# A change to a kernel

A Trainium2 kernel in raw Bass. Each change is traced through the code before it is run; then its result is given, and at the end why.

## The inputs

From the reference program:

~~~python
D_MODEL = 1024
BATCH = 1
SEQ = 256
DEPTH = 2
HEAD_DIM = 64
MIX_WIDTH = D_MODEL
DIFF_WIDTH = MIX_WIDTH // 2
MOBA_WIDTH = MIX_WIDTH - DIFF_WIDTH
DIFF_HEADS = DIFF_WIDTH // (2 * HEAD_DIM)
DIFF_V_DIM = 2 * HEAD_DIM
MOBA_HEADS = MOBA_WIDTH // HEAD_DIM
PROJ_WIDTH = 3 * DIFF_WIDTH + 3 * MOBA_WIDTH
N_BIAS_HEADS = DIFF_HEADS + MOBA_HEADS
D_FF = ((8 * D_MODEL // 3 + 127) // 128) * 128
CONV_WIDTH = 3
DIFF_Q_BLOCK = 128
MOBA_BLOCK = 256
MOBA_TOPK = 3
MOBA_Q_CHUNK = 64
REL_BUCKETS = 32
REL_MAX_EXACT = REL_BUCKETS // 2
REL_MAX_DISTANCE = 1024
NORM_EPS = 1e-6
GRID_W = 64
CTX_LEN = 256
CONV_W = 1024
CONV_K = 3
N_HEADS = 8
N_KV_HEADS = 2
HEAD_DIM_2 = 128
GROUP = N_HEADS // N_KV_HEADS
Q_BLOCK = 128
ROPE_THETA = 10000.0
ROPE_AXIS_DIM = HEAD_DIM_2 // 2
ROPE_PAIRS = ROPE_AXIS_DIM // 2
ATTN_SCALE = HEAD_DIM_2 ** -0.5
GLA_HEADS = 4
GLA_DK = D_MODEL // 2
GLA_DV = D_MODEL
GLA_DKH = GLA_DK // GLA_HEADS
GLA_DVH = GLA_DV // GLA_HEADS
GLA_RANK = 16
def setup_inputs(seed=0):
    out = dict(first_inputs(seed))
    for name, value in second_inputs(seed + 1).items():
        if name != "x":
            out[name + "_2"] = value
    return out
def setup_inputs(seed=0):
    import zlib
    import numpy as np
    out = dict(_drawn_inputs(seed))
    spreads = {}
    factors = {'qk_norm_g': 3.873,
     'diff_subln_g': 4.694,
     'ln_ffn_g': 3.244,
     'conv_b': 3.219,
     'g_post_2': 16.659,
     'q_norm_g_2': 33.803,
     'k_norm_g_2': 30.843,
     'b_decay_fwd_2': 21.482,
     'b_decay_bwd_2': 8.0,
     'gla_norm_g_2': 32.101,
     'b_gate_2': 8.0}
    for name, (base, spread) in spreads.items():
        noise = np.random.default_rng([zlib.crc32(name.encode()), seed]).standard_normal(out[name].shape)
        drawn = base * np.exp(spread * noise) if base else spread * noise
        out[name] = __import__('jax').numpy.asarray(drawn.astype(out[name].dtype))
    for name, factor in factors.items():
        out[name] = (out[name] * factor).astype(out[name].dtype)
    return out
~~~

## The kernel

This version passes the check below. Parts that the changes do not touch are left out, as marked.

~~~python
import concourse.bass as bass
from concourse import mybir
import math
import numpy as np
F32 = mybir.dt.float32
F32R = mybir.dt.float32r
U8 = mybir.dt.uint8
I32 = mybir.dt.int32
ALU = mybir.AluOpType
ACT = mybir.ActivationFunctionType
AX = mybir.AxisListType
ADD, SUB, MUL, MAX, MIN = ALU.add, ALU.subtract, ALU.mult, ALU.max, ALU.min
EPS = 1e-6
BUCKET_STARTS = list(range(17)) + [21, 27, 35, 46, 59, 77, 99, 128, 166, 216]
# ... lines 15 to 17 left out
for _name, _n in (("ln_attn", 16), ("ln_ffn", 16), ("qkg", 8), ("subg", 2), ("cw", 2 * 3 * 44), ("cb", 88),
                  ("c", 16), ("b_ada", 48), ("g_pre", 16), ("g_post", 16), ("cw2", 48), ("glag", 4),
                  ("b_gate", 48)):
    PCOLS[_name] = _at
# ... lines 22 to 27 stand in the diff
LEVELS = (64, 32, 16, 8, 4, 2, 1)
class Engine:
    def __init__(self, name, sem):
        self.name, self.sem, self.count, self.todo, self.seen, self.n = name, sem, 0, [], {}, 0
    def wait(self, *tokens):
        for t in tokens:
            if t is None:
                continue
            sem, value = t
            key = id(sem)
            if self.seen.get(key, 0) < value:
                self.seen[key] = value
                self.todo.append(lambda e, s=sem, v=value: e.wait_ge(s, v))
    def run(self, fn, after=(), inc=True):
        self.wait(*after)
# ... lines 43 to 49 left out
    def last(self):
        return (self.sem, self.count) if self.count else None
class Dma:
    def __init__(self, sem):
        self.sem, self.count = sem, 0
    def start(self, eng, out, in_, after=()):
        eng.wait(*after)
        self.count += 16
        eng.todo.append(lambda e, o=out, i=in_, s=self.sem: e.dma_start(o, i).then_inc(s, 16))
        return (self.sem, self.count)
def V(ap, *dims, off=0):
    return bass.AP(ap.tensor, ap.offset + off, [list(ap.ap[0])] + [list(d) for d in dims])
def program(nc, order, A, sems, sb, banks, out):
    PE, AC, DV, PO, SP = (Engine(n, sems[n]) for n in ("pe", "act", "dve", "pool", "sp"))
    used = []
    MARKS.clear()
    def act(o, i, func, after=(), scale=1.0, bias=None, accum=None):
        kw = {}
        if bias is not None:
            kw["bias"] = bias
        if accum is not None:
            kw["accum_out"] = accum
        return AC.run(lambda e: e.activation(o, i, func, scale=scale, **kw), after)
    def tt(E, o, a, b, op, after=()):
        return E.run(lambda e: e.tensor_tensor(o, a, b, op), after)
    def ts(E, o, a, s1, s2, op0, op1, after=()):
# ... lines 76 to 78 left out
    def stt(o, a, s, b, op0, op1, after=()):
        return DV.run(lambda e: e.scalar_tensor_tensor(out=o, in0=a, scalar=s, in1=b, op0=op0, op1=op1), after)
    def copy(E, o, i, after=()):
        return E.run(lambda e: e.tensor_copy(o, i), after)
    def red(o, i, op, after=(), negate=None):
        return DV.run(lambda e: e.tensor_reduce(out=o, in_=i, axis=AX.X, op=op, negate=negate), after)
    def mm(o, l, r, start, stop, after=(), inc=False):
        PE.n += l.dtype == F32
        return PE.run(lambda e: e.matmul(o, l, r, start=start, stop=stop), after, inc)
    def tp(o, i, ident, after=(), inc=False):
        return PE.run(lambda e: e.transpose(o, i, ident), after, inc)
    def mark(label):
        MARKS.append((label, PE.n))
    def fence():
        return [e.last() for e in (PE, AC, DV, PO)]
# ... lines 94 to 97 left out
        def get(self):
            for _ in self.ids:
                b = self.ids[self.at % len(self.ids)]
                self.at += 1
                if free[b] is not None:
                    toks, free[b] = free[b], None
                    return b, banks[b], toks
            raise AssertionError("every bank of the ring is held")
# ... lines 106 to 114 left out
    def load_upto(n):
        while order is not None and st["load"] <= n and st["load"] < len(order):
# ... lines 117 to 119 left out
            name, idx, cols, kind = order[u]
# ... lines 121 to 165 left out
        _, _, s, q, _ = ready.pop(u)
# ... lines 167 to 189 left out
    def rsqrt(dst, ss, inv, n, after=()):
# ... lines 191 to 201 left out
    def norm_stats(tiles, junk, DG, after):
# ... lines 203 to 205 left out
        for i, t in enumerate(tiles):
# ... lines 207 to 209 left out
            else:
                DV.wait(*after[i], *prev)
# ... lines 212 to 227 left out
    def norm_T(tiles, junk, DG, ring, gain, after, done, side=(), ahead=0):
        side = iter(side)
        dg = norm_stats(tiles, junk, DG, after)
        for _ in range(ahead):
            next(side, None)
        for _ in norm_products(tiles, DG, dg, ring, gain, after, done):
            next(side, None)
        drain(side)
    def gain_mod(l, s, HV, mode, free_):
        MT, GP = sb["MODT"], sb["GP"]
# ... lines 238 to 254 left out
    def group_T(P, col, hi, lo, n0, n1, after, xh=None, xl=None, hdone=None):
# ... lines 256 to 258 left out
        PE.wait(*after)
        hdone = hdone or {}
        for kt in range(8):
            PE.wait(*hdone.get(kt, ()))
# ... lines 263 to 266 left out
    def group_T_half(P, n, hi, lo, after, part, hdone):
        wh, wl = (a.rearrange("p (k c) -> p k c", k=8) for a in (hi, lo))
        PE.wait(*after)
        for kt in range(4 * part, 4 * part + 4):
            PE.wait(*hdone[kt])
# ... lines 272 to 275 left out
    def group_N_gen(name, g, tiles, ring, hdone, res, xh=None, xl=None, by_tile=False):
# ... lines 277 to 279 left out
        def part(i, t, u, hi, lo):
            wh, wl = (a.rearrange("p (k c) -> p k c", k=2) for a in (hi, lo))
            P = got[i][1]
            PE.wait(*got[i][2])
            s = slice(t * 128, (t + 1) * 128)
            for j in range(2):
                kt = 2 * u + j
                PE.wait(*hdone.get(kt, ()))
# ... lines 288 to 291 left out
        if by_tile:
# ... lines 293 to 295 left out
            for i, t in enumerate(tiles):
                for u, (hi, lo, wt) in enumerate(us):
                    PE.wait(*wt)
# ... lines 299 to 304 left out
        for u in range(4):
            hi, lo, wt = get_w(name, g * 4 + u)
            PE.wait(*wt)
# ... lines 308 to 317 left out
        for _ in g:
            pass
    def weave(main, side, ratio=1, steps=None):
        live = True
        acc = 0.0
        n = 0
        while steps is None or n < steps:
            n += 1
            try:
                next(main)
            except StopIteration:
                break
            acc += ratio
            while live and acc >= 1:
                try:
                    acc -= next(side) or 1
                except StopIteration:
                    live = False
        if live and steps is None:
            drain(side)
# ... lines 338 to 340 left out
    low7 = Ring([0, 1, 2, 3, 4, 5, 6])
# ... lines 342 to 346 left out
    mod_done = {0: [], 1: []}
    def ada_steps():
        MT = sb["MODT"]
        for l in range(1):
            for g in range(6):
                b, P, fr = ada_ring.get()
                for u in range(4):
                    w, _, wt = get_w("w_ada", l * 24 + g * 4 + u, kind="raw")
                    PE.wait(t_cs, *fr, *wt)
# ... lines 356 to 370 left out
                if g == 5:
                    k2 = stt(sb["GP"][:, l, :, :], MT[:, l, 8:16, :], 1.0, V(par("g_pre", l * 8, 8), [1, 8], [0, 2]),
# ... lines 373 to 377 left out
    def ada_dve(ring):
        MT, ACC = sb["MODT"], sb["ACC"]
        F = fence()
        acc_free, turn = [F, F], None
        def end(g, toks):
            for s in range(2):
                b, P, fr = ring.get()
                PE.wait(*fr, *toks)
# ... lines 386 to 398 left out
        for g in range(6):
            last = [None, None]
# ... lines 401 to 419 left out
        k2 = stt(sb["GP"][:, 1, :, :], MT[:, 1, 8:16, :], 1.0, V(par("g_pre", 8, 8), [1, 8], [0, 2]), ADD, MUL, [k])
        mod_done[1] = [k, k2]
        yield
    def fill_ada(groups):
        for _ in range(groups):
            for end in ada:
                yield
                if end:
                    break
    BIAS = sb["BIAS"]
    def bias_strips():
        b, P, fr = hi4.get()
        tk = mm(P[0:12, 0:384], sb["RB"][0:32, 0:12], sb["OH"][0:32, 0:384], True, True, fr + [T_bias_in], inc=True)
# ... lines 433 to 443 left out
    QKT, VN, YN, QKN = sb["QKT"], sb["VN"], sb["YN"], sb["QKN"]
    x_done = [[T_x], [T_x]]
    for l in range(2):
# ... lines 447 to 450 left out
        for j in range(2):
            a0 = (l * 4 + 2 * j) * 64
            k1 = tt(DV, sb["LT"][:, 0:64], lr[:, a0:a0 + 64], lr[:, a0 + 64:a0 + 128], MUL, [T_bias_in, T_x, DV.last()])
            k2 = red(sm[:, j:j + 1], sb["LT"][:, 0:64], ADD, [k1])
            k.append(act(sm[:, 2 + j:3 + j], sm[:, j:j + 1], ACT.Exp, [k2]))
        k1 = tt(DV, sm[:, 4:5], sm[:, 3:4], sm[:, 2:3], SUB, k)
# ... lines 457 to 460 left out
        def gain1(name):
            def f(kt, b, P, tk):
                g = par(name, l * 8 + kt)
                a = act(HH[:, kt, 0:256], P[:, 0:256], ACT.Copy, [tk], scale=g)
                d = stt(HL[:, kt, 0:256], P[:, 0:256], g, HH[:, kt, 0:256].bitcast(F32), MUL, SUB, [a])
                let(b, d)
                return [a, d]
            return f
# ... lines 469 to 475 stand in the diff
        mark(f"b1.{l} qkv")
        qk_done, v_done = {}, {}
        pend = None
        FQ = fence()
        def qk_finish(sec, kn):
            for half in range(2):
                b, P, fr = all8.get()
                PE.wait(*fr)
# ... lines 484 to 494 left out
        for sec in range(6):
# ... lines 496 to 512 left out
            for t, (b, P, tk) in enumerate(got):
                k2 = tt(DV, QKN[:, sec % 2, t, :].rearrange("p (h d) -> p h d", d=64),
# ... lines 515 to 522 left out
        FA = fence()
        e_done, e_free, pt_free = {}, [FA] * 4, [FA] * 2
# ... lines 525 to 527 left out
        def scores(u):
# ... lines 529 to 534 left out
            kk = QKT[p0:p0 + 64, fam * 8 + 4 + ft, :]
            PE.wait(*fr, qk_done[(fam * 3, ft // 2)], qk_done[(fam * 3 + 1, ft // 2)])
# ... lines 537 to 572 left out
        def trans(u):
            e = u % 4
            b, P, fr = tp_ring.get()
            PE.wait(*fr, e_done[u])
# ... lines 577 to 584 left out
        def values(u):
# ... lines 586 to 588 left out
            if fam == 0:
                h, dv, per = s // 2, 128, 2
                c0 = h * 128
            else:
                h, dv, per = s, 64, 4
# ... lines 594 to 598 left out
            PE.wait(*fr, pt_done[u], *v_done.values())
# ... lines 600 to 620 left out
        def attn1():
            us = [u for u in range(16)]
            tr_ = [u for u in us if u >= 8 or u % 2 == 1]
            ev = []
            for u in range(20):
                if u < 16:
                    scores(u)
                if 0 <= u - 1 < 16:
                    probs(u - 1)
                if u - 2 in tr_:
                    trans(u - 2)
                if u - 3 in tr_:
# ... lines 633 to 640 stand in the diff
            weave(attn1(), norm_products((2, 3), sb["DG1"], dgc, Ring([7]), gain_mod(0, 1, sb["XN1"], "dve", hvf),
                                         ctx_after, hd2), 0.5)
            norm_prev += [x for v in hvf for x in v]
        mark(f"b1.{l} wout")
        yd = {}
        for kt2 in range(4):
            b, P, fr = all8.get()
            PE.wait(*fr, *y_done)
            for f in range(2):
                for t in range(2):
                    kt = kt2 * 2 + f
                    tk = tp(P[:, (f * 2 + t) * 128:(f * 2 + t + 1) * 128], YN[:, t, kt * 128:(kt + 1) * 128], IDENT,
                            inc=f == 1 and t == 1)
# ... lines 654 to 657 left out
            a = act(oh, Pv, ACT.Copy, [tk, t_cols], scale=g)
            d = stt(ol, Pv, g, oh.bitcast(F32), MUL, SUB, [a])
            let(b, d)
            yd[2 * kt2] = yd[2 * kt2 + 1] = [a, d]
        xd = [[], []]
        for g in range(2):
            for t, (b, P, tk) in enumerate(group_N(f"w_out{l}", g, (0, 1), all8, yd, by_tile=g == 1)):
                xs = sb["XS"][:, t, g * 512:(g + 1) * 512]
                k = tt(DV, xs, P[:, :], xs, ADD, [tk])
                let(b, k)
# ... lines 668 to 674 stand in the diff
        for i in (4, 5, 6, 7):
            free[i] = None
        FF = fence()
# ... lines 678 to 680 left out
        def ff_up(j):
# ... lines 682 to 687 left out
            C = sb["FC"]
# ... lines 689 to 713 left out
        def ff_down(j):
            hi, lo, wt = get_w(f"w_down{l}", j)
            s = j % 3
            PE.wait(*wt, *a_done[j])
            for t in range(2):
                for g in range(2):
                    b, P, fr = accs[t * 2 + g]
                    PE.wait(*fr)
# ... lines 722 to 734 left out
        x_done = [[], []]
        for t in range(2):
            for g in range(2):
                b, P, _ = accs[t * 2 + g]
                xs = sb["XS"][:, t, g * 512:(g + 1) * 512]
                k = tt(DV, xs, P[:, :], xs, ADD, [tk])
                let(b, k)
# ... lines 742 to 771 stand in the diff
        for i in range(2):
            g = sb["GN"][:, i, :]
            t_rope.append(tt(DV, sb["ROPE"][:, i, 0, :, :], sb["ROPE"][:, i, 0, :, :],
                             V(g, [0, 2], [1, 128]), MUL, [tt_, k]))
            for t in range(2):
                for hf in range(2):
# ... lines 778 to 785 stand in the diff
            norm_T((0, 1), sb["JUNK"], sb["DG2"], low7, gain_mod(0, 0, sb["HV"], "act", hvf), [F0] * 2, hd,
                   ada)
        mark(f"b2.{l} gla in")
        F1 = fence()
        GQ, GK, GV = sb["GQ"], sb["GK"], sb["GV"]
        tiles4 = (0, 1, 2, 3)
        hi, lo, wt = get_w(f"wr{l}", 0, cols=256)
        b, P, fr = all8.get()
        wh, wl = (a.rearrange("p (k c) -> p k c", k=8) for a in (hi, lo))
        PE.wait(*wt, *fr)
        for kt in range(8):
            PE.wait(*hd[kt])
# ... lines 798 to 825 left out
        def gla(ring):
            LA, E4, B, TRI = sb["LA"], sb["E4"], sb["BC"], sb["TRI"]
            attT, attX, ST, KE = sb["ATT"], sb["ATX"], sb["ST"], sb["KE"]
            state_done = []
            for s in (1, 0):
                full = s in streams
                F = fence() + sp_done
                got, ks, la = {}, {}, []
                for i in range(5):
                    if i < 4:
                        b, P, fr = ring.get()
                        c = s * 256 + (i // 2) * 128
                        tk = mm(P[:, :], sb["RT"][0:33, c:c + 128], sb["WDEC"][:, (i % 2) * 512:(i % 2 + 1) * 512],
                                True, True, fr + [k_rt, t_wd, k1s], inc=True)
                        got[i] = (b, P, tk)
                    if i >= 1:
                        b, P, tk = got[i - 1]
                        ka = act(E4[:, i - 1, :], P[:, :], ACT.Abs, [tk] + F)
                        kb = ts(DV, LA[:, i - 1, :], P[:, :], 0.0, None, MIN, None, [ka] + F)
                        let(b, kb)
                        ks[i - 1] = (act(E4[:, i - 1, :], E4[:, i - 1, :], ACT.Exp, [ka], scale=-1.0), kb)
                    yield
# ... lines 848 to 854 stand in the diff
                        d, hp = i // 2, i % 2
                        b, P, fr = ring.get()
                        PE.wait(*fr, *la)
                        for hh in range(2):
                            h = hp * 2 + hh
                            o = hh * 256
                            sl = slice(h * 128, (h + 1) * 128)
                            if d == 0:
                                mm(P[:, o:o + 256], LA[:, 0, sl], TRI[:, 0:256], True, False)
                                tk = mm(P[:, o + 128:o + 256], LA[:, 2, sl], TRI[:, 0:128], False, True, inc=True)
# ... lines 865 to 868 left out
                    if i >= 1:
                        d, hp = (i - 1) // 2, (i - 1) % 2
                        b, P, tk = got[i - 1]
                        k = act(B[:, d, hp * 2:hp * 2 + 2, :].rearrange("p h n -> p (h n)"), P[:, :], ACT.Copy, [tk] + F)
                        let(b, k)
                        bd.append(k)
                    yield
                q = GQ[:, :, s * 256:(s + 1) * 256]
                kk = GK[:, :, s * 256:(s + 1) * 256]
                sdone = bd + [gk_done, gq_done, gv_done, la[-1]]
                ad = [None, None]
# ... lines 880 to 998 stand in the diff
                        if i < 4:
                            d, hp = i // 2, i % 2
                            M, km = dm[d]
                            b, P, fr = ring.get()
                            PE.wait(*fr, *km)
                            for hh in range(2):
                                for t in range(2):
                                    tk = tp(P[:, (hh * 2 + t) * 128:(hh * 2 + t + 1) * 128],
                                            M[:, hp * 2 + hh, t * 128:(t + 1) * 128], IDENT, inc=hh == 1 and t == 1)
                            k = act(KE[:, i, :, :].rearrange("p a n -> p (a n)"), P[:, :], ACT.Copy,
# ... lines 1009 to 1011 left out
                        if 1 <= i < 5:
                            d, hp = (i - 1) // 2, (i - 1) % 2
                            b, P, fr = ring.get()
                            PE.wait(*fr, got[i - 1])
# ... lines 1016 to 1021 left out
                        if 2 <= i < 6:
                            d, hp = (i - 2) // 2, (i - 2) % 2
# ... lines 1024 to 1031 left out
                for h in range(5):
                    if h < 4:
                        b, P, fr = ring.get()
                        PE.wait(*fr, *ad, *xd_)
                        if s == 0:
                            PE.wait(*state_done, *dm[0][1], *dm[1][1])
# ... lines 1038 to 1060 left out
                for t in range(2):
                    v = V(GV[:, s * 2 + t, 0:1], [256, 4], [1, 256])
                    og_done.append(tt(PO, v, v, V(gs[:, 1, t * 4:t * 4 + 1], [1, 4], [0, 256]), MUL, [k]))
                yield
        og_done = []
        AF = sb["AF"]
        fA = fence()
        wk = {"af": [fA, fA]}
        af_done = []
        ns = 1 if last else 2
# ... lines 1071 to 1077 stand in the diff
                    b, P, fr = ring.get()
                    group_T_half(P, NT, hi, lo, fr + wt, 0, hd)
                    yield
                    tk = group_T_half(P, NT, hi, lo, (), 1, hd)
                    put_w(tk)
                    pb[nm] = (b, P[:, 0:NT], tk)
                    if nm == "c":
                        kc = act(c_sb, pb[nm][1], ACT.Copy, [tk] + wk["af"][i])
# ... lines 1086 to 1112 left out
        def split_ab(kt, v, after, n=NT):
# ... lines 1114 to 1129 left out
        def norm_heads(P, n, i, t, slot, kr):
# ... lines 1131 to 1133 left out
            if t >= 2:
                g = sb["GN"][:, i, :]
                k1 = tt(DV, qn.rearrange("p (h d) -> p h d", d=128), qn.rearrange("p (h d) -> p h d", d=128),
# ... lines 1137 to 1144 left out
            k1 = tt(DV, qn.rearrange("p (h d) -> p h d", d=128), qn.rearrange("p (h d) -> p h d", d=128),
                    V(ro[:, i, 0, t, 0:1], [0, n], [1, 128]), MUL, ks)
            k1 = tt(DV, qn, qn, t2[:, 0:n * 128], ADD, [k1])
# ... lines 1148 to 1152 left out
        def heads(got, keys, g):
# ... lines 1154 to 1163 left out
            for t, (b, P, _) in enumerate(got):
                k0, k1 = norm_heads(P[:, 0:n * 128], n, 1 if keys else 0, t, t, kr)
# ... lines 1166 to 1168 left out
            for h in range(n):
                b, P, fr = lo4.get()
                PE.wait(*fr, *kn)
                for i, t in enumerate(tl):
                    tk = tp(P[:, i * 128:(i + 1) * 128], sb["QNB"][:, t, h * 128:(h + 1) * 128], IDENT,
                            inc=i == len(tl) - 1)
# ... lines 1175 to 1187 left out
        S = sb["S"]
# ... lines 1189 to 1234 left out
        def attn2(ring):
            AE, AP2, AR = sb["AE"], sb["APT"], sb["AR"]
            drain_gen = q_end
            for _ in drain_gen:
                yield
            F4 = fence()
            e_free, p_free = [F4, F4, F4, F4], [F4, F4]
# ... lines 1242 to 1264 left out
            def tr_(j):
# ... lines 1266 to 1269 left out
                PE.wait(*fr, ed[j])
# ... lines 1271 to 1276 left out
            def pv_(j):
# ... lines 1278 to 1283 left out
                PE.wait(*fr, pd[j], *v2_done)
# ... lines 1285 to 1306 left out
        def z_stage(name, value, ring):
            r = {}
            F = fence()
            zb_free = [F, F]
            for ft in range(8):
# ... lines 1312 to 1317 left out
                kt_ = act(z, P[:, 0:NT], ACT.Tanh, [tk] + zb_free[i], scale=0.5)
                kz = stt(z, z, 1.0, P[:, 0:NT], ADD, MUL, [kt_])
# ... lines 1320 to 1322 left out
                yield r
        ab = []
        def val_b(ft, z, kz):
            return stt(z, z, 0.5, QT[:, ft, 0:NT], MUL, MUL, [kz] + o_done)
# ... lines 1327 to 1332 stand in the diff
        def val_c(ft, z, kz):
            b, P, fr = hi4.get()
            PE.wait(*fr, *og_done)
            nt = NT // 128
            for t in range(nt):
                tk = tp(P[:, t * 128:(t + 1) * 128], GV[:, t, ft * 128:(ft + 1) * 128], IDENT, inc=t == nt - 1)
            k = ts(DV, z, z, 0.5, None, MUL, None, [kz])
            k = stt(z, P[:, 0:NT], par("glag", l * 2 + ft % 2), z, MUL, MUL, [tk, k])
# ... lines 1341 to 1386 left out
        x_done = []
        first, dgs = {}, {}
        norm_prev += F6 + [x for v in sd.values() for x in v]
        for g in range(2):
            res, at = [], 0
            for _ in group_N_gen(f"wo2{l}", g, tlist, (lo4, hi4)[g] if nt == 4 else all8, sd, res, ABH, ABL, by_tile=g == 1):
                while at < len(res):
# ... lines 1394 to 1398 left out
                    k2 = copy(DV, sb["XS"][:, i, g * 512:(g + 1) * 512], P[:, :], [k] + F6)
# ... lines 1400 to 1412 left out
        allx = [x for v in x_done for x in v]
        if not last:
            mark("b2.1 norm")
            hd3 = {}
            for s in range(2):
                hvf = [list(norm_prev), list(norm_prev)]
                drain(norm_products((2 * s, 2 * s + 1), sb["DG2"][:, 2 * s:2 * s + 2, :], dgs[s], all8,
                                    gain_mod(1, s, sb["HV" if s == 0 else "HV1"], ("act", "dve")[s], hvf),
                                    x_done[2 * s:2 * s + 2], hd3))
# ... lines 1422 to 1428 stand in the diff
                t_out = odma.start(SP, out[0, t * 128:(t + 1) * 128, :], sb["XS"][:, t, :], x_done[t])
            SP.wait(t_out)
    SP.wait(*sp_done)
    mark("end")
    return used, {"pe": PE, "act": AC, "dve": DV, "pool": PO, "sp": SP}
def build(nc, args, out):
    base = 16512
    class Map:
        def __init__(self):
            self.t = {}
        def put(self, name, off, shape, dt=F32):
            n = int(np.prod(shape[1:])) * (1 if dt == U8 else 4)
            h = nc.alloc_sbuf_tensor_at(name, shape, dt, offset=base + off)
            self.t[name] = h
            return -(-(off + n) // 32) * 32
# ... lines 1444 to 1447 left out
    o = m.put("HTH", o, [128, 8, 512], F32R)
    o = m.put("HTL", o, [128, 8, 512], F32R)
    D = o
# ... lines 1451 to 1457 stand in the diff
    o = m.put("RS", o, [128, 3, 32])
    o = m.put("SS", o, [128, 8])
    o = m.put("GSS", o, [128, 2, 16])
# ... lines 1461 to 1465 left out
    o = m.put("ROPE", o, [128, 2, 2, 2, 128])
    o = m.put("GN", o, [128, 2, 128])
    C = o
    q = m.put("XS", C, [128, 4, 1024])
    m.put("QT", C, [128, 8, 512])
# ... lines 1471 to 1477 stand in the diff
    m.put("VV", q + 4096, [128, 4, 256])
    m.put("BC", q, [128, 2, 4, 256])
    g = q + 8192
# ... lines 1481 to 1495 left out
    m.put("DG2", n, [128, 4, 128])
    z = m.put("ATT", Z, [128, 8, 128])
    z = m.put("ATX", z, [128, 8, 128])
# ... lines 1499 to 1510 stand in the diff
    m.t["end2"] = max(e, zw + 4096)
    qq = m.put("QNB", v, [128, 4, 512])
    m.put("QT2", v + 8192, [128, 512])
    m.put("SQ3", v + 10240, [128, 512])
    p = m.put("YN", C + 16384, [128, 2, 1024])
    p = m.put("QKN", p, [128, 2, 2, 512])
    p = m.put("VN", p, [128, 2, 1024])
# ... lines 1518 to 1524 stand in the diff
    p = m.put("DG1", p, [128, 2, 128])
    p = m.put("SQ", p, [128, 2, 512])
    p = m.put("AROW1", p, [2, 512])
# ... lines 1528 to 1543 left out
    sb = m.t
    names = ["pe", "act", "dve", "pool", "sp"] + [f"raw{i}" for i in range(5)] + \
        ["ada0", "ada1", "ada2", "cst", "cst2", "bias",  "xs", "sp0", "sp1", "gd", "td", "wd", "rdl", "out"]
    sems = {n: nc.alloc_semaphore("s_" + n) for n in names}
    banks = [nc.alloc_psum_tensor(f"pb{i}", [128, 512], F32) for i in range(8)]
    order, _ = program(nc, None, args, sems, sb, banks, out)
    _, E = program(nc, order, args, sems, sb, banks, out)
    print({k: len(e.todo) for k, e in E.items()})
    with nc.Block() as block:
        @block.sync
        def _(eng):
# ... lines 1555 to 1557 left out
        def _(eng):
# ... lines 1559 to 1561 left out
        def _(eng):
# ... lines 1563 to 1565 left out
        def _(eng):
            for f in E["pool"].todo:
                f(eng)
        @block.tensor
        def _(eng):
            for f in E["pe"].todo:
                f(eng)
def shape_constants():
    ident = np.eye(128, dtype=np.float32)
# ... lines 1575 to 1584 stand in the diff
    for i in range(256):
        onehot[bucket[255 - i], i] = 1.0
    maskrow = np.zeros((12, 384), np.float32)
    maskrow[:, 256:] = -1e30
    pos = np.arange(256)
    fr = (10000.0 ** (-np.arange(32, dtype=np.float32) * 2.0 / 64)).astype(np.float32)
# ... lines 1591 to 1594 left out
    rope = np.stack([Ct, St]).reshape(2, 2, 128, 128).transpose(2, 0, 1, 3).astype(np.float32)
    return dict(ident=ident, tri=tri, mask=mask, onehot=onehot, maskrow=maskrow, rope=np.ascontiguousarray(rope))
def lay_out(inp):
# ... lines 1598 to 1625 left out
    wdec = np.zeros((2, 33, 1024), np.float32)
# ... lines 1627 to 1644 left out
def kernel(**inputs):
# ... lines 1646 to 1649 left out
    for name, a in lay_out(inputs).items():
        a = np.ascontiguousarray(a)
        arrays["in_" + name] = a
        args[name] = nc.dram_tensor("in_" + name, a.shape, mybir.dt.from_np(a.dtype), kind="ExternalInput").ap()
    args["rscr"] = nc.dram_tensor("rscr", (12, 128, 384), F32, kind="Internal").ap()
    args["xscr"] = nc.dram_tensor("xscr", (1, 512, 1024), F32, kind="Internal").ap()
# ... lines 1656 to 1659 left out
~~~

## The check

Each version is built for the chip and then run in the instruction-level simulator with its race detector on. The run must end, and the outputs must be finite and agree with the reference within bounds. A version can fail by a data race, a semaphore race, a deadlock, NaN or inf, wrong values, a read of memory that it has not written, or a refusal by the build. The simulator fills memory that was never written with NaN and refuses most reads of bytes that still belong to an earlier tile.

## Change 1, to the kernel above

~~~diff
--- before.py
+++ after.py
@@ -22,6 +22,9 @@
     _at += _n
 NPAR = _at
 MARKS = []
+GA = [(2, 5, 2, 1, 2), (1, 3, 1, 0, 0)]
+IC = 3.5
+PC = (6, 10)
 RA = [2.0, 1.8]
 BO = [(3, 4, 3), (6, 4, 4)]
 RB = [(2, 2, 2.8, 4), (1.4, 1, 1.2, 2.6)]
@@ -469,7 +472,7 @@
         mark(f"b1.{l} norm")
         hd = {}
         norm_T((0, 1), sb["XN1"], sb["DG1"], low7, gain1("ln_attn"), x_done, hd,
-               fill_ada(2), 5)
+               fill_ada(GA[l][0]), GA[l][1])
         if l == 0:
             t_bias = bias_strips()
             t_mask = copy(DV, sb["MASK"][:, :], sb["MASKF"][:, :], [T_const])
@@ -633,8 +636,9 @@
                     values(u - 3)
                 yield
         if l == 0:
-            weave(attn1(), fill_ada(1), 0.4)
+            weave(attn1(), fill_ada(GA[l][2]), 0.4)
         else:
+            assert mod_done[0]
             ctx_after = [[T_const]] * 2
             dgc = norm_stats((2, 3), sb["XN1"], sb["DG1"], ctx_after)
             hvf = [list(norm_prev), list(norm_prev)]
@@ -668,7 +672,7 @@
                 xd[t].append(k)
         mark(f"b1.{l} norm2")
         hd = {}
-        norm_T((0, 1), sb["XN1"], sb["DG1"], low7, gain1("ln_ffn"), xd, hd, fill_ada(1), 2)
+        norm_T((0, 1), sb["XN1"], sb["DG1"], low7, gain1("ln_ffn"), xd, hd, fill_ada(GA[l][3]), GA[l][4])
         mark(f"b1.{l} ffn")
         up_ring = Ring([0, 1, 2, 3])
         accs = [(i, banks[i], free[i]) for i in (4, 5, 6, 7)]
@@ -742,30 +746,21 @@
                 x_done[t].append(k)
     mark("b2")
     spill = [Dma(sems["sp0"]), Dma(sems["sp1"])]
-    sp_done = [spill[0].start(PO, A["xscr"][0, 0:256, :].rearrange("(t p) d -> p t d", p=128),
+    sp_done = [spill[0].start(AC, A["xscr"][0, 0:256, :].rearrange("(t p) d -> p t d", p=128),
                               sb["XS"][:, 0:2, :], x_done[0] + x_done[1])]
-    sp_done.append(spill[1].start(PO, A["xscr"][0, 256:512, :].rearrange("(t p) d -> p t d", p=128),
+    sp_done.append(spill[1].start(AC, A["xscr"][0, 256:512, :].rearrange("(t p) d -> p t d", p=128),
                                   sb["XS"][:, 2:4, :], [T_const]))
     x_done += [[T_const], [T_const]]
     gdma, tdma, wdma, rdma = Dma(sems["gd"]), Dma(sems["td"]), Dma(sems["wd"]), Dma(sems["rdl"])
     odma = Dma(sems["out"])
     MT, GP = sb["MODT"], sb["GP"]
     ASC = 128 ** -0.5
-    for l in range(2):
-        last = l == 1
-        NT = 256 if last else 512
-        streams = (0,) if last else (1, 0)
-        if l == 0:
-            mark("b2.0 norm")
-        if l:
-            hd = hd3
-        F0 = [x for v in x_done for x in v] if l else fence()
+    def tables(l, F0):
         tabs = []
         for i, nm in enumerate(("q", "k")):
-            tabs.append(tdma.start(PO, sb["GN"][:, i, :], V(A["qkn"][l * 2 + i:l * 2 + i + 1, :], [1, 128])
-                                   if False else bass.AP(A["qkn"].tensor, A["qkn"].offset + (l * 2 + i) * 128,
+            tabs.append(tdma.start(AC, sb["GN"][:, i, :], bass.AP(A["qkn"].tensor, A["qkn"].offset + (l * 2 + i) * 128,
                                                          [[0, 128], [1, 128]]), F0))
-            tabs.append(tdma.start(PO, sb["ROPE"][:, i, :, :, :], A["rope"], F0))
+            tabs.append(tdma.start(AC, sb["ROPE"][:, i, :, :, :], A["rope"], F0))
         tt_ = tabs[-1]
         k = ts(DV, sb["GN"][:, 0, :], sb["GN"][:, 0, :], ASC, None, MUL, None, [tt_])
         t_rope = []
@@ -778,8 +773,20 @@
                     o = V(sb["ROPE"][:, i, 1, t, hf * 32:hf * 32 + 1], [64, 2], [1, 32])
                     t_rope.append(tt(DV, o, o, V(sb["GN"][:, i, (1 - hf) * 32:(1 - hf) * 32 + 1], [64, 2], [1, 32]),
                                      MUL, [tt_, k]))
-        t_wd = wdma.start(PO, sb["WDEC"][:, :], A["wdec"][l, :, :], F0)
+        return t_rope
+    for l in range(2):
+        last = l == 1
+        NT = 256 if last else 512
+        streams = (0,) if last else (1, 0)
         if l == 0:
+            mark("b2.0 norm")
+        if l:
+            hd = hd3
+            t_rope = t_rope_next
+        F0 = [x for v in x_done for x in v] if l else fence()
+        t_wd = wdma.start(AC, sb["WDEC"][:, :], A["wdec"][l, :, :], F0)
+        if l == 0:
+            t_rope = tables(0, F0)
             hd = hd2
             norm_prev += F0
             hvf = [F0, F0]
@@ -848,7 +855,7 @@
                 for i in range(4):
                     k = act(E4[:, i, :], E4[:, i, :], ACT.Ln, [ks[i][0], t_one], bias=sb["ONE"][:, 0:1])
                     la.append(tt(DV, LA[:, i, :], LA[:, i, :], E4[:, i, :], SUB, [k, ks[i][1]]))
-                yield
+                yield PC[l]
                 bd = []
                 for i in range(5):
                     if i < 4:
@@ -880,119 +887,108 @@
                 xd_ = []
                 items = []
                 if full:
-                    items = [("diag", hp, 0) for hp in range(2)]
-                    items += [("level", d, h) for d in range(2) for h in LEVELS]
-                    items += [("cross", d, 128) for d in range(2)]
-                items += [("edge", d, 0) for d in range(2)]
+                    items = [("diag", hp) for hp in range(2)] + [("level", h) for h in LEVELS] + [("level", 128)]
+                items += [("edge", d) for d in range(2)]
                 n = len(items)
-                slot, mslot, c = {}, {}, 0
-                MBS = [sb[f"MB{i}"][:, :, :] for i in range(3)]
-                for j, it in enumerate(items):
-                    if it[0] != "diag":
-                        slot[j], mslot[j] = c % 2, c % 3
-                        c += 1
+                nbuf = 6 if last else 5
+                BUF = [sb[f"BUF{i}"][:, :, :] for i in range(nbuf)]
+                buf_free = [list(F) for _ in range(nbuf)]
+                bufs, c = {}, (nbuf - 16) % nbuf * full
+                for j, (kind, _) in enumerate(items):
+                    w = {"diag": 0, "level": 2, "edge": 1}[kind]
+                    bufs[j] = [(c + i) % nbuf for i in range(w)]
+                    c += w
                 e_done, m_done, c_done = {}, {}, {}
-                m_free = [list(F), list(F), list(F)]
-                e_free = [list(F), list(F)]
-                def views(h):
+                def decay(j):
+                    kind, h = items[j]
+                    if kind == "diag":
+                        return
+                    after = sdone + [x for i in bufs[j] for x in buf_free[i]]
+                    if kind == "edge":
+                        E, bv = BUF[bufs[j][0]], B[:, h, :, :]
+                        if s == 0:
+                            e_done[j] = [act(E, bv, ACT.Exp, after)]
+                        else:
+                            end = V(bv, [256, 4], [0, 256], off=255 if h == 0 else 0)
+                            k1 = tt(DV, E, end, bv, SUB, after)
+                            e_done[j] = [act(E, E, ACT.Exp, [k1])]
+                        return
+                    K, Q = (BUF[i] for i in bufs[j])
                     nb = 1024 // (2 * h)
                     up = lambda a: V(a, [2 * h, nb], [1, h], off=h)
                     dn = lambda a: V(a, [2 * h, nb], [1, h])
-                    per = lambda a, st_, off: V(a, [st_, 4], [2 * h, 128 // h], [1, h], off=off)
-                    return nb, up, dn, per
-                def decay(j):
-                    kind, d, h = items[j]
+                    b0, b1 = B[:, 0, :, :], B[:, 1, :, :]
+                    ref0 = V(b0, [2 * h, nb], [0, h], off=h - 1)
+                    ref1 = V(b1, [2 * h, nb], [0, h], off=h)
+                    tt(DV, dn(K), ref0, dn(b0), SUB, after)
+                    k1 = tt(DV, up(K), ref1, up(b1), SUB)
+                    tt(DV, up(Q), up(b0), ref0, SUB)
+                    k2 = tt(DV, dn(Q), dn(b1), ref1, SUB)
+                    e_done[j] = [act(K, K, ACT.Exp, [k1]), act(Q, Q, ACT.Exp, [k2])]
+                def scale(j):
+                    kind, h = items[j]
                     if kind == "diag":
                         return
-                    i = slot[j]
-                    E, bv = sb["EB"][:, i, :, :], B[:, d, :, :]
                     if kind == "edge":
-                        if s == 0:
-                            e_done[j] = act(E, bv, ACT.Exp, e_free[i] + sdone)
-                        else:
-                            end = V(bv, [256, 4], [0, 256], off=255 if d == 0 else 0)
-                            k1 = tt(DV, E, end, bv, SUB, e_free[i] + sdone)
-                            e_done[j] = act(E, E, ACT.Exp, [k1])
+                        E = BUF[bufs[j][0]]
+                        m_done[j] = [tt(DV, E, q if s == 0 else kk, E, MUL, e_done[j] + sdone)]
                         return
-                    nb, up, dn, per = views(h)
-                    ref = V(bv, [2 * h, nb], [0, h], off=h - 1 if d == 0 else h)
-                    hi_, lo_ = (up, dn) if d == 0 else (dn, up)
-                    k1 = tt(DV, hi_(E), hi_(bv), ref, SUB, e_free[i] + sdone)
-                    k2 = tt(DV, lo_(E), ref, lo_(bv), SUB)
-                    e_done[j] = act(E, E, ACT.Exp, [k2] + sdone)
-                def scale(j):
-                    kind, d, h = items[j]
-                    if kind == "diag":
-                        return
-                    i = slot[j]
-                    E, M = sb["EB"][:, i, :, :], MBS[mslot[j]]
-                    if kind == "edge":
-                        k = tt(DV, M, q if s == 0 else kk, E, MUL, [e_done[j]] + m_free[mslot[j]] + sdone)
-                        m_done[j] = e_free[i] = [k]
-                        return
-                    nb, up, dn, per = views(h)
-                    qo, ko = (h, 0) if d == 0 else (0, h)
-                    k1 = tt(PO if h >= 4 else DV, per(M, 256, qo), per(q, 512, qo), per(E, 256, qo), MUL,
-                            [e_done[j]] + m_free[mslot[j]] + sdone)
-                    k2 = tt(DV, per(M, 256, ko), per(kk, 512, ko), per(E, 256, ko), MUL,
-                            [e_done[j]] + m_free[mslot[j]] + sdone)
-                    m_done[j] = e_free[i] = [k1, k2]
+                    K, Q = (BUF[i] for i in bufs[j])
+                    k1 = tt(DV, K, kk, K, MUL, [e_done[j][0]] + sdone)
+                    k2 = tt(PO, Q, q, Q, MUL, [e_done[j][1]] + sdone)
+                    m_done[j] = [k1, k2]
                 def product(j):
-                    kind, d, h = items[j]
+                    kind, h = items[j]
                     if kind == "edge":
                         return
                     r = []
-                    if kind == "cross":
+                    for hp in ((h,) if kind == "diag" else range(2)):
                         b, P, fr = ring.get()
-                        PE.wait(*fr, *m_done[j])
-                        M = MBS[mslot[j]]
+                        PE.wait(*fr, *(sdone if kind == "diag" else m_done[j]))
                         for x in range(4):
-                            kp = M[:, x, 0:128] if d == 0 else M[:, x, 128:256]
-                            qp = M[:, x, 128:256] if d == 0 else M[:, x, 0:128]
-                            tk = mm(P[:, x * 128:(x + 1) * 128], kp, qp, True, True, inc=x == 3)
-                        r.append((b, P, tk, 0))
-                    else:
-                        for hp in ((d,) if kind == "diag" else range(2)):
-                            b, P, fr = ring.get()
-                            PE.wait(*fr, *(sdone if kind == "diag" else m_done[j]))
-                            for x in range(4):
-                                hd_, sl = hp * 2 + x // 2, slice((x % 2) * 128, (x % 2 + 1) * 128)
-                                if kind == "diag":
-                                    l_, r_ = kk[:, hd_, sl], q[:, hd_, sl]
-                                else:
-                                    l_ = r_ = MBS[mslot[j]][:, hd_, sl]
-                                tk = mm(P[:, x * 128:(x + 1) * 128], l_, r_, True, True, inc=x == 3)
-                            r.append((b, P, tk, hp))
-                    if kind != "diag":
-                        m_free[mslot[j]] = [tk]
+                            o = P[:, x * 128:(x + 1) * 128]
+                            hd_, t = hp * 2 + x // 2, x % 2
+                            sl = slice(t * 128, t * 128 + 128)
+                            if kind == "diag":
+                                l_, r_ = kk[:, hd_, sl], q[:, hd_, sl]
+                            elif h < 128:
+                                l_, r_ = BUF[bufs[j][0]][:, hd_, sl], BUF[bufs[j][1]][:, hd_, sl]
+                            else:
+                                ks_, qs_ = slice(hp * 128, hp * 128 + 128), slice((1 - hp) * 128, (2 - hp) * 128)
+                                l_, r_ = BUF[bufs[j][0]][:, x, ks_], BUF[bufs[j][1]][:, x, qs_]
+                            tk = mm(o, l_, r_, True, True, inc=x == 3)
+                        r.append((b, P, tk, hp))
+                    for i in bufs[j]:
+                        buf_free[i] = [tk]
                     c_done[j] = r
                 def keep(j):
-                    kind, d, h = items[j]
+                    kind, h = items[j]
                     for b, P, tk, hp in c_done.get(j, ()):
                         P4 = P[:, :].rearrange("p (a n) -> p a n", a=4)
                         o = attT[:, hp * 4:hp * 4 + 4, :]
                         if kind == "diag":
                             k = ad[hp] = stt(o, P4, 2.0, V(sb["IDENT"][:, 0:1], [0, 4], [1, 128]), MUL, MUL, [tk] + F)
-                        elif kind == "level":
-                            m0 = (d * 7 + LEVELS.index(h)) * 128
-                            mk = V(sb["MASK"][:, m0:m0 + 1], [0, 4], [1, 128])
+                        elif h < 128:
+                            mk = V(sb["MASK"][:, LEVELS.index(h) * 128:LEVELS.index(h) * 128 + 1], [0, 4], [1, 128])
                             k = ad[hp] = DV.run(lambda e, o=o, mk=mk, P4=P4: e.copy_predicated(o, mk, P4),
                                                 [tk, ad[hp], t_mask])
                         else:
-                            k = act(attX[:, d * 4:d * 4 + 4, :], P4, ACT.Copy, [tk] + F)
+                            k = act(attX[:, hp * 4:hp * 4 + 4, :], P4, ACT.Copy, [tk] + F)
                             xd_.append(k)
                         let(b, k)
-                for j in range(n + 4):
-                    if j < n:
+                for j in range(n + 3):
+                    if j < n and last:
                         decay(j)
-                    if 0 <= j - 4 < n:
-                        keep(j - 4)
                     if 0 <= j - 3 < n:
-                        product(j - 3)
+                        keep(j - 3)
+                    if 0 <= j - 2 < n:
+                        product(j - 2)
                     if 0 <= j - 1 < n:
                         scale(j - 1)
-                    yield 2
-                dm = [(MBS[mslot[n - 2 + d]], m_done[n - 2 + d]) for d in range(2)]
+                    if j < n and not last:
+                        decay(j)
+                    yield IC
+                dm = [(BUF[bufs[n - 2 + d][0]], m_done[n - 2 + d]) for d in range(2)]
                 if s == 1:
                     got = {}
                     for i in range(7):
@@ -1071,7 +1067,7 @@
         def branch_a(ring):
             for ft in range(8):
                 i = ft % 2
-                c_sb, u_sb, cv = sb["WA"][:, i, 0, 0:NT], sb["WA"][:, i, 1, 0:NT], sb["WA"][:, i, 2, 0:NT]
+                c_sb, u_sb, cv = (sb["WA1" if last else "WA"][:, i, w_, 0:NT] for w_ in range(3))
                 pb = {}
                 for nm in ("c", "x", "b", "z"):
                     hi, lo, wt = get_w(f"wa{l}", {"b": 0, "c": 8, "x": 16, "z": 24}[nm] + ft)
@@ -1327,6 +1323,8 @@
         mark(f"b2.{l} zb")
         for ab in z_stage(f"wzb{l}", val_b, lo4):
             pass
+        if not last:
+            t_rope_next = tables(1, fence())
         mark(f"b2.{l} outB")
         more = iter(()) if last else ada_dve(hi4)
         weave(branch_out(1, lo4, ab), more, 1, 17)
@@ -1422,7 +1420,7 @@
         if not last:
             sp_done = []
             for s in range(2):
-                sp_done.append(spill[s].start(PO, A["xscr"][0, s * 256:(s + 1) * 256, :].rearrange("(t p) d -> p t d", p=128),
+                sp_done.append(spill[s].start(AC, A["xscr"][0, s * 256:(s + 1) * 256, :].rearrange("(t p) d -> p t d", p=128),
                                               sb["XS"][:, 2 * s:2 * s + 2, :], allx + [xr]))
         else:
             for t in range(2):
@@ -1451,7 +1449,7 @@
     o = m.put("IDENT", D, [128, 128])
     o = m.put("PAR", o, [128, NPAR])
     o = m.put("TRI", o, [128, 384])
-    o = m.put("MASK", o, [128, 14 * 128], U8)
+    o = m.put("MASK", o, [128, 7 * 128], U8)
     o = m.put("MODT", o, [128, 2, 24, 2])
     o = m.put("GP", o, [128, 2, 8, 2])
     o = m.put("CS", o, [128, 2, 16])
@@ -1471,7 +1469,6 @@
     m.put("ARAW", C, [128, 3, 1024])
     m.put("LA", C, [128, 4, 512])
     m.put("E4", C + 8192, [128, 4, 512])
-    m.put("EB", C + 8192, [128, 2, 4, 256])
     m.put("KE", C + 8192, [128, 4, 4, 128])
     m.put("KT", q, [128, 2, 512])
     m.put("ACC", q, [128, 2, 2, 512])
@@ -1499,12 +1496,13 @@
     z = m.put("ST", z, [128, 2, 4, 256])
     z = m.put("RT", z, [33, 512])
     z = m.put("SQ2", z, [128, 256])
+    m.put("BUF5", m.put("WA1", z, [128, 2, 3, 256]), [128, 4, 256])
     z = m.put("WA", z, [128, 2, 3, 512])
     zmax = z
     zw = m.put("WDEC", z, [33, 1024])
-    m.put("MB2", zw, [128, 4, 256])
-    m.put("MB0", C, [128, 4, 256])
-    m.put("MB1", C + 4096, [128, 4, 256])
+    for i in range(4):
+        m.put(f"BUF{i}", C + 4096 * i, [128, 4, 256])
+    m.put("BUF4", zw, [128, 4, 256])
     m.put("ABH", Z, [128, 8, 512], F32R)
     e = m.put("ABL", Z + 16384, [128, 8, 512], F32R)
     e = m.put("ZB", e, [128, 2, 512])
@@ -1518,7 +1516,7 @@
     qkt_at = p
     p = m.put("QKT", p, [128, 16, 256])
     p = m.put("BIAS", p, [128, 12, 384])
-    m.put("MASKF", p, [128, 14 * 128])
+    m.put("MASKF", p, [128, 7 * 128])
     p = m.put("E3", p, [128, 4, 384])
     p = m.put("PT3", p, [128, 2, 384])
     p = m.put("XN1", p, [128, 2, 1024])
@@ -1575,10 +1573,8 @@
     s, t = np.arange(128)[:, None], np.arange(128)[None, :]
     tri = np.concatenate([(s <= t), np.ones((128, 128)), (s >= t)], axis=1).astype(np.float32) / np.float32(16)
     masks = []
-    for d in range(2):
-        for h in LEVELS:
-            a, b = (s, t) if d == 0 else (t, s)
-            masks.append((a // (2 * h) == b // (2 * h)) & (a % (2 * h) < h) & (b % (2 * h) >= h))
+    for h in LEVELS:
+        masks.append((s // (2 * h) == t // (2 * h)) & (s // h != t // h))
     mask = np.concatenate(masks, axis=1).astype(np.float32)
     bucket = np.searchsorted(np.array(BUCKET_STARTS), np.arange(256), side="right") - 1
     onehot = np.zeros((32, 384), np.float32)
~~~

### Trace

1. The hunks, in order.
   - Constants `GA`, `IC`, `PC`.
   - The `fill_ada` counts in the `ln_attn` norm, in `attn1` and in the `ln_ffn` norm, plus `assert mod_done[0]`.
   - `xscr`, `GN`, `ROPE` and `WDEC` DMAs move from PO to AC. Table loading becomes `tables(l, F0)`, with layer 1's call after `zb` of layer 0. `t_wd` is issued first.
   - `yield PC[l]`.
   - GLA items: the two directions of a level merge. `EB`/`MB*` become `BUF0..5`, with new `decay`, `scale`, `product` and `keep`, a shorter pipeline and `yield IC`.
   - `WA` becomes `WA1` in the last layer.
   - `MASK`/`MASKF` halve to 7*128, and the host masks change to match.

2. The `ada` groups. Before: 2+1+1 in layer 0, then 2, so six by the layer 1 norm. Now: `GA[0]` gives 2+2+1 = 5, and `GA[1][0]` = 1 makes six. `norm_T` ends with `drain(side)`, and `weave` drains its side when `steps is None`, so partial groups finish. Group 5 therefore still runs in the layer 1 norm, before the assert and before `gain_mod(0, 1, ...)`. `mod_done[0]` itself is set in left-out lines. `ahead` values of 5, 2, 3 and 0 only call `next(side, None)`. Banks: `low7` omits bank 7, and more groups inside `attn1` use the same `ada_ring` that already ran there.

3. DMAs on AC. Can AC hang on its own queue? Every token given to `start` belongs to work emitted earlier in one global order, so no cycle is possible through these waits. A plain fp32 copy with no cast may be issued from ACT by the Trainium skill's page on DMA. Four table loads share `td`; the consumer waits on `tabs[-1]`, the full total of all four, so a partial count cannot satisfy it. Spills use one semaphore each, and `sp_done` still enters `F = fence() + sp_done`.

4. The moved table load. Could layer 1's `GN`/`ROPE` overwrite layer 0's while they are read? The printed readers are in `norm_heads`, emitted with the heads before `attn2` and `zb`. `tables(1, fence())` waits on the last tokens of PE, ACT, DVE and Pool, hence on all those readers. `ROPE` and `GN` lie below `C`, outside the printed overlays. `t_rope = t_rope_next` is bound before layer 1 uses it. Whether a left-out line still names `tt_` cannot be seen.

5. `WDEC` in layer 1. With Z as origin: `ATT`, `ATX`, `ST` take 16384, `RT` 2048, `SQ2` 1024, `WA` 12288, so `WDEC` starts at 31744 and overlaps the tail of `ABL` (ends 32768) and `ZB`. The load waits on every `x_done`, each a DVE result of both output groups, hence after the PE reads of `ABL`. The wait list is unchanged; only the issuer differs.

6. Mathematics of one level, h=64. `K` on the lower half is `ref0 - b0` with `ref0` at offset 63, and on the upper half `ref1 - b1` with `ref1` at offset 64. `Q` is `b0 - ref0` above and `b1 - ref1` below. b0 falls with position and b1 rises, so every exponent is at most zero and no inf arises. Lower s with upper t is the forward term; upper s with lower t is the backward one. The mask `(s // 2h == t // 2h) & (s // h != t // h)` is exactly the union of the old two. The diagonal keeps its factor 2.0. The seven levels cover all off-diagonal elements of a 128 block once.

7. The h=128 item. hp=0 takes `K[0:128]` and `Q[128:256]`, as old d=0 did; hp=1 takes `K[128:256]` and `Q[0:128]`, as old d=1 did. `keep` writes `attX[hp*4...]`, matching the old d index, and `xd_` still receives two tokens. Views: nb = 4, step 256, in range of 1024 elements. At h=1: nb = 512, step 2, offset at most 1.

8. Waits within `decay` and `scale`. The first DVE subtraction carries `after` for both buffers; the next three follow it on DVE and read none of its output. `act(K...)` waits k1, the later of K's two writes; `act(Q...)` waits k2. K is scaled on DVE after `e_done[j][0]`, Q on Pool after `e_done[j][1]`. PE waits on both `m_done` tokens. All these Pool operands are SBUF, so its missing PSUM access is not touched.

9. Buffer rotation, layer 0 (`nbuf` = 5). Start c = (5-16)%5 = 4.
   - Items 2..9 get (4,0), (1,2), (3,4), (0,1), (2,3), (4,0), (1,2), (3,4). Edges get 0 and 1.
   - Item 4 reuses 4, held by item 2. The loop issues `product(j - 2)` before `decay(j)` when not last, so `buf_free[4]` already carries item 2's token.
   - Edge item 11 takes 1, held by item 8, whose product is emitted at j=10.

10. Layer 1, s=0 (`nbuf` = 6, start (6-16)%6 = 2). Here `decay(j)` runs first. Items get (2,3), (4,5), (0,1), repeating, ending with (4,5) for item 9 and edges 0, 1. Item 5 reuses item 2's pair, whose product came at j=4. Edge 10 uses buffer 0, freed by item 7 at j=9. With s=1 not full, c = 0 and the edges again take 0 and 1.

11. Overlays. `BUF0`/`BUF1` lie on `LA`, `BUF2`/`BUF3` on `E4` and `KE`. First writes wait on `sdone`: `bd` follows the PE reads of `LA`, and `la[-1]` follows the reads of `E4`. Does the `KE` copy destroy a live edge buffer? The edges are always in 0 and 1, and `KE` covers only 2 and 3. `BUF3`'s last PE reader, item 9, precedes the transposes whose P the `KE` copy consumes; PE matmuls complete in order. Entering s=0, `F` fences PE before `LA` and the buffers are rewritten.

12. `BUF5`. `WA1` is 2*3*256*4 = 6144 bytes, and `BUF5` adds 4096: 10240, within `WA`'s 12288. It is used only when last, where `branch_a` uses `WA1`, ending exactly where `BUF5` begins. The prior layer's `WA` accesses fall under the fence. `BUF4` replaces `MB2` at `zw`, with the same size, so `end2` keeps its place relative to Z.

13. Banks and masks. `keep(j - 3)` precedes `product(j - 2)`, so at most two banks stay held across a yield, as before. `MASK` and `MASKF` are both 896 wide, and the highest read is 6*128+128 = 896. `weave` accepts 3.5, 6 and 10, because `acc` may go negative, and the remaining side is drained. Which rings are shared stands in left-out lines.

14. Weighing. No printed line yields a race, stale read or wrong term. The riskiest new access is the five-buffer reuse, `decay(j)` over item j-2's first buffer. It is closed by `buf_free[i] = [tk]` set in `product(j - 2)` just before it. Remaining risk lies in left-out users of `tt_`, of `WA` or of Pool's former waits. The forecast is that the check passes.

Verdict before the run: it passes the check (chance of passing: 84 in 100).

### Result

The version passed the check.

## Why change 1 passed

A near version failed with a data race:

~~~text
RaceCondition: Single-core race (core 0)
WRITE(BUF4_107) without proper synchronization with prior op READ(BUF4_107) which is PE instruction #4486, but this WRITE is only synchronized with PE instructions through #4485.
Prior Instruction I-16003 :  PE Matmult wait:S[s_pool]>=131 out=[dt.float32@pb7_set:[[512, 128], [1, 128]]] in=[dt.float32@BUF0_103_set:[[1024, 128], [1, 128]], dt.float32@BUF4_107_set:[[1024, 128], [1, 128]]] start_tensor_calc=True stop_tensor_calc=True tile_size=(128, 128) tile_position=(0, 0) 
[cut]
~~~

From that version to this one (the hunks that bear on the fault; 3 others are left out):

~~~diff
--- before.py
+++ after.py
@@ -890,10 +891,11 @@
                 items += [("edge", d) for d in range(2)]
                 n = len(items)
-                BUF = [sb[f"BUF{i}"][:, :, :] for i in range(5)]
-                buf_free = [list(F) for _ in range(5)]
-                bufs, c = {}, 4 * full
+                nbuf = 6 if last else 5
+                BUF = [sb[f"BUF{i}"][:, :, :] for i in range(nbuf)]
+                buf_free = [list(F) for _ in range(nbuf)]
+                bufs, c = {}, (nbuf - 16) % nbuf * full
                 for j, (kind, _) in enumerate(items):
                     w = {"diag": 0, "level": 2, "edge": 1}[kind]
-                    bufs[j] = [(c + i) % 5 for i in range(w)]
+                    bufs[j] = [(c + i) % nbuf for i in range(w)]
                     c += w
                 e_done, m_done, c_done = {}, {}, {}
@@ -976,5 +978,5 @@
                         let(b, k)
                 for j in range(n + 3):
-                    if j < n:
+                    if j < n and last:
                         decay(j)
                     if 0 <= j - 3 < n:
@@ -984,4 +986,6 @@
                     if 0 <= j - 1 < n:
                         scale(j - 1)
+                    if j < n and not last:
+                        decay(j)
                     yield IC
                 dm = [(BUF[bufs[n - 2 + d][0]], m_done[n - 2 + d]) for d in range(2)]
@@ -1064,5 +1068,5 @@
             for ft in range(8):
                 i = ft % 2
-                c_sb, u_sb, cv = sb["WA"][:, i, 0, 0:NT], sb["WA"][:, i, 1, 0:NT], sb["WA"][:, i, 2, 0:NT]
+                c_sb, u_sb, cv = (sb["WA1" if last else "WA"][:, i, w_, 0:NT] for w_ in range(3))
                 pb = {}
                 for nm in ("c", "x", "b", "z"):
@@ -1493,4 +1497,5 @@
     z = m.put("RT", z, [33, 512])
     z = m.put("SQ2", z, [128, 256])
+    m.put("BUF5", m.put("WA1", z, [128, 2, 3, 256]), [128, 4, 256])
     z = m.put("WA", z, [128, 2, 3, 512])
     zmax = z
~~~

The delicate place is the reuse of five `BUF` buffers in layer 0. Started at 4, items 2 to 9 take (4,0), (1,2), (3,4), (0,1), (2,3), (4,0), (1,2), (3,4). Item j therefore reuses a buffer of item j-2: item 4 takes 4 from item 2, and item 9 takes 4 from item 7.

The waits come from `buf_free[i]`, which starts as `F`; only `product` puts the PE token of an item's own reads there, in `buf_free[i] = [tk]`. `product(j - 2)` must therefore be emitted before `decay(j)`. The new `if j < n and not last:` places `decay(j)` after it. In layer 1, `decay(j)` still comes first, but six buffers push the reuse back to item j-3, whose product came one trip earlier.

The near version had five buffers and `decay(j)` first everywhere, so the wait used a token older than item j-2's product. Its message names a matmul reading `BUF0` and `BUF4`, the pair of items 2 and 7. The next write of `BUF4` after either one is in `decay` of item 4 or 9, by the printed rotation; the cut message prints neither the writer nor the layer. The deciding rule comes from the code: a wait does not cover a token recorded after it is emitted. `BUF5` fits because the last layer uses `WA1`.

The trace in hindsight. The forecast was right. Steps 9 and 10 decided it: they ran both rotations and, for the loop order of each layer and sample items, placed the product before the reusing `decay`, and step 14 named the layer 0 reuse as the riskiest access. Step 4 on `tt_` and step 13 on rings rested partly on left-out lines. The pass settles for the simulator the doubts over left-out users of `tt_` and `WA` and over Pool's former waits. The chip was not run.

To carry over. When a rotation of buffers takes its waits from a token list filled as code is emitted, compute the reuse distance in items and check that the last reader of the reused buffer is emitted before the writer collects its waits, for each buffer count and loop order.
